# Prompt indexer scores contract over all 128 partitions: query tile held twice, single-buffered, with one load semaphore and a halved Relu

A Trainium2 kernel in raw Bass, reviewed for correctness before it was run.

## The reference

~~~python
import math
import jax, jax.numpy as jnp
from jax import lax
import numpy as np
D_MODEL = 1024
BATCH = 1
SEQ = 2048
DEPTH = 1
DEC_BATCH = 8
DEC_SEQ = 8
PAST_LEN = 4096
PAGE_SIZE = 128
HEAD_DIM = 64
ATTN_WIDTH = D_MODEL // 2
N_HEADS = ATTN_WIDTH // HEAD_DIM
N_KV_HEADS = 2
Q_PER_KV = N_HEADS // N_KV_HEADS
KV_WIDTH = N_KV_HEADS * HEAD_DIM
N_IDX_HEADS = 4
IDX_DIM = 64
TOPK_MAX = 256
Q_BLOCK = 128
ROPE_THETA = 10000.0
SSM_WIDTH = D_MODEL - ATTN_WIDTH
SSM_GROUP = 16
N_SSM_GROUPS = SSM_WIDTH // SSM_GROUP
SSM_STATE = 64
DT_MIN = 1e-3
DT_MAX = 1e-1
D_FF = 4 * D_MODEL
RMS_EPS = 1e-6
NEG = -1e30
OFF_Q = 0
OFF_K = OFF_Q + ATTN_WIDTH
OFF_V = OFF_K + KV_WIDTH
OFF_QI = OFF_V + KV_WIDTH
OFF_KI = OFF_QI + N_IDX_HEADS * IDX_DIM
OFF_WI = OFF_KI + IDX_DIM
OFF_U = OFF_WI + N_IDX_HEADS
IN_WIDTH = OFF_U + SSM_WIDTH
kernel_name = 'hymba_dsa_s5_decoder_step'
def rmsnorm(x, g):
    xf = x.astype(jnp.float32)
    y = xf * lax.rsqrt(jnp.mean(xf * xf, axis=-1, keepdims=True) + RMS_EPS)
    return (y * g.astype(jnp.float32)).astype(x.dtype)
def rope(x, pos):
    half = x.shape[-1] // 2
    inv = ROPE_THETA ** (-jnp.arange(half, dtype=jnp.float32) / half)
    ang = pos.astype(jnp.float32)[:, None] * inv[None, :]
    cos = jnp.cos(ang)[None, :, None, :]
    sin = jnp.sin(ang)[None, :, None, :]
    xf = x.astype(jnp.float32)
    x1, x2 = xf[..., :half], xf[..., half:]
    return jnp.concatenate([x1 * cos - x2 * sin, x1 * sin + x2 * cos], axis=-1).astype(x.dtype)
def mixer_inputs(x, pos, g_pre, w_in):
    B, T, _ = x.shape
    proj = rmsnorm(x, g_pre) @ w_in
    q = rope(proj[..., OFF_Q:OFF_K].reshape(B, T, N_HEADS, HEAD_DIM), pos)
    k = rope(proj[..., OFF_K:OFF_V].reshape(B, T, N_KV_HEADS, HEAD_DIM), pos)
    v = proj[..., OFF_V:OFF_QI].reshape(B, T, N_KV_HEADS, HEAD_DIM)
    qi = rope(proj[..., OFF_QI:OFF_KI].reshape(B, T, N_IDX_HEADS, IDX_DIM), pos)
    ki = rope(proj[..., OFF_KI:OFF_WI].reshape(B, T, 1, IDX_DIM), pos)[:, :, 0]
    wi = proj[..., OFF_WI:OFF_U]
    u = proj[..., OFF_U:]
    return q, k, v, qi, ki, wi, u
def indexer_topk(qi, wi, ki, q_pos, topk):
    s = jnp.einsum('bqhd,bld->bqhl', qi.astype(jnp.float32), ki.astype(jnp.float32)) * (IDX_DIM ** -0.5)
    score = jnp.einsum('bqhl,bqh->bql', jax.nn.relu(s), wi.astype(jnp.float32)) * (N_IDX_HEADS ** -0.5)
    key_pos = jnp.arange(ki.shape[1], dtype=jnp.int32)
    admissible = key_pos[None, :] <= q_pos[:, None]
    score = jnp.where(admissible[None], score, -jnp.inf)
    _, idx = lax.top_k(score, topk)
    valid = idx <= q_pos[None, :, None]
    return idx, valid
def sparse_attend(q, kg, vg, valid):
    B, Q = q.shape[:2]
    qg = q.reshape(B, Q, N_KV_HEADS, Q_PER_KV, HEAD_DIM).astype(jnp.float32)
    logits = jnp.einsum('bqngd,bqknd->bqngk', qg, kg.astype(jnp.float32)) * (HEAD_DIM ** -0.5)
    logits = jnp.where(valid[:, :, None, None, :], logits, NEG)
    p = jax.nn.softmax(logits, axis=-1)
    o = jnp.einsum('bqngk,bqknd->bqngd', p, vg.astype(jnp.float32))
    return o.reshape(B, Q, ATTN_WIDTH).astype(q.dtype)
def dsa_prompt(q, k, v, qi, ki, wi):
    B, T = q.shape[:2]
    nb = T // Q_BLOCK
    topk = min(TOPK_MAX, T // 4)
    take = jax.vmap(lambda rows, ids: rows[ids])
    def to_blocks(a):
        return jnp.moveaxis(a.reshape((B, nb, Q_BLOCK) + a.shape[2:]), 1, 0)
    def one_block(args):
        qb, qib, wib, start = args
        q_pos = start + jnp.arange(Q_BLOCK, dtype=jnp.int32)
        idx, valid = indexer_topk(qib, wib, ki, q_pos, topk)
        return sparse_attend(qb, take(k, idx), take(v, idx), valid)
    starts = jnp.arange(nb, dtype=jnp.int32) * Q_BLOCK
    out = lax.map(one_block, (to_blocks(q), to_blocks(qi), to_blocks(wi), starts))
    return jnp.moveaxis(out, 0, 1).reshape(B, T, ATTN_WIDTH)
def gather_paged(pool, new, idx, page_table):
    DB = idx.shape[0]
    n_pages = page_table.shape[1]
    past_len = n_pages * PAGE_SIZE
    page = jnp.minimum(idx // PAGE_SIZE, n_pages - 1)
    phys = jnp.take_along_axis(page_table, page.reshape(DB, -1), axis=1).reshape(idx.shape)
    past_rows = pool[phys, idx % PAGE_SIZE]
    new_rows = jax.vmap(lambda rows, ids: rows[ids])(new, jnp.clip(idx - past_len, 0, new.shape[1] - 1))
    in_past = (idx < past_len).reshape(idx.shape + (1,) * (past_rows.ndim - 3))
    return jnp.where(in_past, past_rows, new_rows)
def s5_scan(u, h0_re, h0_im, lam_re, lam_im, log_dt, b_re, b_im, c_re, c_im, d_skip):
    B, T, _ = u.shape
    uf = u.astype(jnp.float32).reshape(B, T, N_SSM_GROUPS, SSM_GROUP)
    dt = jnp.exp(log_dt.astype(jnp.float32))[:, None]
    lr, li = lam_re.astype(jnp.float32), lam_im.astype(jnp.float32)
    mag = jnp.exp(lr * dt)
    ar, ai = mag * jnp.cos(li * dt), mag * jnp.sin(li * dt)
    den = lr * lr + li * li
    cr = ((ar - 1.0) * lr + ai * li) / den
    ci = (ai * lr - (ar - 1.0) * li) / den
    br, bi = b_re.astype(jnp.float32), b_im.astype(jnp.float32)
    bbr = cr[..., None] * br - ci[..., None] * bi
    bbi = cr[..., None] * bi + ci[..., None] * br
    bu_re = jnp.einsum('gpc,btgc->btgp', bbr, uf)
    bu_im = jnp.einsum('gpc,btgc->btgp', bbi, uf)
    h0r, h0i = h0_re.astype(jnp.float32), h0_im.astype(jnp.float32)
    bu_re = bu_re.at[:, 0].add(ar * h0r - ai * h0i)
    bu_im = bu_im.at[:, 0].add(ar * h0i + ai * h0r)
    a_re = jnp.broadcast_to(ar, (1, T, N_SSM_GROUPS, SSM_STATE))
    a_im = jnp.broadcast_to(ai, (1, T, N_SSM_GROUPS, SSM_STATE))
    def combine(e1, e2):
        a1r, a1i, b1r, b1i = e1
        a2r, a2i, b2r, b2i = e2
        return (a1r * a2r - a1i * a2i, a1r * a2i + a1i * a2r,
                a2r * b1r - a2i * b1i + b2r, a2r * b1i + a2i * b1r + b2i)
    _, _, hr, hi = lax.associative_scan(combine, (a_re, a_im, bu_re, bu_im), axis=1)
    y = (jnp.einsum('gcp,btgp->btgc', c_re.astype(jnp.float32), hr)
         - jnp.einsum('gcp,btgp->btgc', c_im.astype(jnp.float32), hi)
         + d_skip.astype(jnp.float32).reshape(N_SSM_GROUPS, SSM_GROUP) * uf)
    return y.reshape(B, T, SSM_WIDTH), hr[:, -1], hi[:, -1]
def glu_out(y, w_glu, b_glu, dtype):
    z = jax.nn.gelu(y)
    gate = jax.nn.sigmoid(z @ w_glu.astype(jnp.float32) + b_glu.astype(jnp.float32))
    return (z * gate).astype(dtype)
def residual_block(x, a_o, s_o, w_out, g_post, g_ffn_pre, w_up, w_down, g_ffn_post):
    mix = jnp.concatenate([a_o, s_o], axis=-1) @ w_out
    x = x + rmsnorm(mix, g_post)
    hdn = jnp.square(jax.nn.relu(rmsnorm(x, g_ffn_pre) @ w_up))
    return x + rmsnorm(hdn @ w_down, g_ffn_post)
def setup_inputs(seed: int = 0) -> dict:
    key = jax.random.key(seed)
    ks = jax.random.split(key, 32)
    n_pages = PAST_LEN // PAGE_SIZE
    n_used = DEC_BATCH * n_pages
    n_phys = n_used + max(1, n_used // 4)
    nrm = jax.random.normal
    f32 = jnp.float32
    page_table = jax.random.permutation(ks[0], n_phys)[:n_used].reshape(DEC_BATCH, n_pages).astype(jnp.int32)
    log_dt = jax.random.uniform(ks[1], (DEPTH, N_SSM_GROUPS), f32, math.log(DT_MIN), math.log(DT_MAX))
    lam_im = (jnp.pi * jnp.arange(SSM_STATE, dtype=f32))[None, None, :] + 0.01 * nrm(ks[2], (DEPTH, N_SSM_GROUPS, SSM_STATE), f32)
    return {
        'x_prompt': nrm(ks[3], (BATCH, SEQ, D_MODEL), f32),
        'x_sample': nrm(ks[4], (DEC_BATCH, DEC_SEQ, D_MODEL), f32),
        'cache_k': nrm(ks[5], (DEPTH, n_phys, PAGE_SIZE, N_KV_HEADS, HEAD_DIM), f32),
        'cache_v': nrm(ks[6], (DEPTH, n_phys, PAGE_SIZE, N_KV_HEADS, HEAD_DIM), f32),
        'cache_kidx': nrm(ks[7], (DEPTH, n_phys, PAGE_SIZE, IDX_DIM), f32),
        'state_ssm_re': 0.5 * nrm(ks[8], (DEPTH, DEC_BATCH, N_SSM_GROUPS, SSM_STATE), f32),
        'state_ssm_im': 0.5 * nrm(ks[9], (DEPTH, DEC_BATCH, N_SSM_GROUPS, SSM_STATE), f32),
        'page_table': page_table,
        'norm_mix_pre': 1.0 + 0.05 * nrm(ks[10], (DEPTH, D_MODEL), f32),
        'w_in': nrm(ks[11], (DEPTH, D_MODEL, IN_WIDTH), f32) * D_MODEL ** -0.5,
        'lambda_re': -0.5 + 0.01 * nrm(ks[12], (DEPTH, N_SSM_GROUPS, SSM_STATE), f32),
        'lambda_im': lam_im,
        'log_dt': log_dt,
        'b_re': nrm(ks[13], (DEPTH, N_SSM_GROUPS, SSM_STATE, SSM_GROUP), f32) * (2 * SSM_GROUP) ** -0.5,
        'b_im': nrm(ks[14], (DEPTH, N_SSM_GROUPS, SSM_STATE, SSM_GROUP), f32) * (2 * SSM_GROUP) ** -0.5,
        'c_re': nrm(ks[15], (DEPTH, N_SSM_GROUPS, SSM_GROUP, SSM_STATE), f32) * (2 * SSM_STATE) ** -0.5,
        'c_im': nrm(ks[16], (DEPTH, N_SSM_GROUPS, SSM_GROUP, SSM_STATE), f32) * (2 * SSM_STATE) ** -0.5,
        'd_skip': nrm(ks[17], (DEPTH, SSM_WIDTH), f32),
        'w_glu': nrm(ks[18], (DEPTH, SSM_WIDTH, SSM_WIDTH), f32) * SSM_WIDTH ** -0.5,
        'b_glu': 0.01 * nrm(ks[19], (DEPTH, SSM_WIDTH), f32),
        'w_out': nrm(ks[20], (DEPTH, ATTN_WIDTH + SSM_WIDTH, D_MODEL), f32) * (ATTN_WIDTH + SSM_WIDTH) ** -0.5,
        'norm_mix_post': 1.0 + 0.05 * nrm(ks[21], (DEPTH, D_MODEL), f32),
        'norm_ffn_pre': 1.0 + 0.05 * nrm(ks[22], (DEPTH, D_MODEL), f32),
        'w_up': nrm(ks[23], (DEPTH, D_MODEL, D_FF), f32) * D_MODEL ** -0.5,
        'w_down': nrm(ks[24], (DEPTH, D_FF, D_MODEL), f32) * D_FF ** -0.5,
        'norm_ffn_post': 1.0 + 0.05 * nrm(ks[25], (DEPTH, D_MODEL), f32),
    }
def reference(x_prompt, x_sample, cache_k, cache_v, cache_kidx, state_ssm_re, state_ssm_im, page_table,
              norm_mix_pre, w_in, lambda_re, lambda_im, log_dt, b_re, b_im, c_re, c_im, d_skip,
              w_glu, b_glu, w_out, norm_mix_post, norm_ffn_pre, w_up, w_down, norm_ffn_post):
    past_len = page_table.shape[1] * PAGE_SIZE
    dec_b, dec_t = x_sample.shape[0], x_sample.shape[1]
    pos_p = jnp.arange(x_prompt.shape[1], dtype=jnp.int32)
    pos_s = past_len + jnp.arange(dec_t, dtype=jnp.int32)
    topk_s = min(TOPK_MAX, (past_len + dec_t) // 4)
    hp, hs = x_prompt, x_sample
    kp_l, vp_l, kip_l, srp_l, sip_l = [], [], [], [], []
    ks_l, vs_l, kis_l, srs_l, sis_l = [], [], [], [], []
    for l in range(DEPTH):
        ssm_w = (lambda_re[l], lambda_im[l], log_dt[l], b_re[l], b_im[l], c_re[l], c_im[l], d_skip[l])
        tail = (w_out[l], norm_mix_post[l], norm_ffn_pre[l], w_up[l], w_down[l], norm_ffn_post[l])
        q, k, v, qi, ki, wi, u = mixer_inputs(hp, pos_p, norm_mix_pre[l], w_in[l])
        a_o = dsa_prompt(q, k, v, qi, ki, wi)
        h0 = jnp.zeros((hp.shape[0], N_SSM_GROUPS, SSM_STATE), jnp.float32)
        y_ssm, hr, hi = s5_scan(u, h0, h0, *ssm_w)
        s_o = glu_out(y_ssm, w_glu[l], b_glu[l], hp.dtype)
        hp = residual_block(hp, a_o, s_o, *tail)
        kp_l.append(k); vp_l.append(v); kip_l.append(ki); srp_l.append(hr); sip_l.append(hi)
        q, k, v, qi, ki, wi, u = mixer_inputs(hs, pos_s, norm_mix_pre[l], w_in[l])
        ki_past = cache_kidx[l][page_table].reshape(dec_b, past_len, IDX_DIM)
        ki_all = jnp.concatenate([ki_past, ki.astype(ki_past.dtype)], axis=1)
        idx, valid = indexer_topk(qi, wi, ki_all, pos_s, topk_s)
        kg = gather_paged(cache_k[l], k, idx, page_table)
        vg = gather_paged(cache_v[l], v, idx, page_table)
        a_o = sparse_attend(q, kg, vg, valid)
        y_ssm, hr, hi = s5_scan(u, state_ssm_re[l], state_ssm_im[l], *ssm_w)
        s_o = glu_out(y_ssm, w_glu[l], b_glu[l], hs.dtype)
        hs = residual_block(hs, a_o, s_o, *tail)
        ks_l.append(k); vs_l.append(v); kis_l.append(ki); srs_l.append(hr); sis_l.append(hi)
    return (hp, hs,
            jnp.stack(kp_l), jnp.stack(vp_l), jnp.stack(kip_l), jnp.stack(srp_l), jnp.stack(sip_l),
            jnp.stack(ks_l), jnp.stack(vs_l), jnp.stack(kis_l), jnp.stack(srs_l), jnp.stack(sis_l))
_drawn_inputs = setup_inputs
def setup_inputs(seed=0):
    import zlib
    import numpy as np
    out = dict(_drawn_inputs(seed))
    spreads = {}
    factors = {'lambda_re': 4.195, 'b_glu': 8.0}
    for name, (base, spread) in spreads.items():
        noise = np.random.default_rng([zlib.crc32(name.encode()), seed]).standard_normal(out[name].shape)
        drawn = base * np.exp(spread * noise) if base else spread * noise
        out[name] = __import__('jax').numpy.asarray(drawn.astype(out[name].dtype))
    for name, factor in factors.items():
        out[name] = (out[name] * factor).astype(out[name].dtype)
    return out
~~~

## The kernel before

This version passed the check below.

Parts that the change does not touch are left out, as marked.

~~~python
from contextlib import ExitStack
import numpy as np
import concourse.bass as bass
from concourse import mybir
from concourse.alu_op_type import AluOpType as ALU
ACT = mybir.ActivationFunctionType
AX = mybir.AxisListType
F32 = mybir.dt.float32
F32R = mybir.dt.float32r
I32 = mybir.dt.int32
BF16 = mybir.dt.bfloat16
I8 = mybir.dt.int8
P = 128
D = 1024
KD = D // P
SEQ = 2048
NPT = SEQ // P
NT = NPT + 1
NTOK = NT * P
DECB, DECT = 8, 8
NS = DECB * DECT
PAST = 4096
PAGE = 128
NPAGE = PAST // PAGE
HD = 64
NH, NKV, NIH = 8, 2, 4
QPK = NH // NKV
TOPK = 256
OFF_K, OFF_V, OFF_QI, OFF_KI, OFF_WI, OFF_U, IN_W = 512, 640, 768, 1024, 1088, 1092, 1604
BANKS = ((0, 512), (512, 768), (768, 1092), (1092, 1604))
G, GC, SS = 32, 16, 64
GP = G // 2
CH = 8
NCH = NTOK // CH
NCP = SEQ // CH
NCU = NCP + DECB
DFF = 4096
EPS = 1e-6
PI2_HI = 6.28125
PI2_LO = float(2 * np.pi - PI2_HI)
ROUND = 1.5 * 2.0 ** 23
DT, MAG, TH, K1, K2, RS, RC, SIN, COS, AR, AI, DEN, CR, CI, X, Y_, W_, R8, PR, PI_, NAI = range(21)
NEG = -1e30
# ... lines 44 to 53 left out
def project_inputs(nc, A, ident, out_ok, stored, par):
    with ExitStack() as ctx:
        sb = lambda n, s, d=F32: ctx.enter_context(nc.sbuf_tensor(n + "_sb1", s, d))
        sem = lambda n: ctx.enter_context(nc.semaphore(n))
        R = {n: sb(n, s) for n, s in (("kiT", [P, NTOK]), ("V", [P, NT, P]), ("wi", [P, NT, NIH]))}
# ... lines 59 to 85 left out
        pp = [ctx.enter_context(nc.psum_tensor(f"pp{j}", [P, 512], F32)) for j in range(4)]
        pt = [ctx.enter_context(nc.psum_tensor(f"pt{j}", [P, 4, P], F32)) for j in range(2)]
# ... lines 88 to 101 left out
        with nc.Block() as block:
            def store_tile(sp, t):
# ... lines 104 to 107 left out
                sp.dma_start(A[ko][a:a + m, :], qk[0:m, s, 8:10, :]).then_inc(out_ok[s], 16)
                sp.dma_start(A[io][a:a + m, :], qi[0:m, s, 4, :]).then_inc(out_ok[s], 16)
                sp.wait_ge(pr_ok, 4 * t + 4)
                sp.dma_start(A[vo][a:a + m, :], pr[0:m, s, OFF_V:OFF_QI]).then_inc(out_ok[s], 16)
# ... lines 112 to 115 left out
                for n, z, k in (("qh_d", qh, "kh_d"), ("ql_d", ql, "kl_d")):
                    sp.dma_start(A[n][t], z[:, s].bitcast(F32)).then_inc(out_ok[s], 16)
                    sp.dma_start(A[k][:, cols], (kh if k == "kh_d" else kl)[:, s].bitcast(F32)).then_inc(out_ok[s], 16)
                sp.dma_start(A["qi_d"][t], qiT[:, s]).then_inc(out_ok[s], 16)
            def store_keys(sp, a, b):
                sp.wait_ge(te_ok, 4 * b)
                sp.wait_ge(copied, b)
                sp.dma_start(A["kiT_d"][:, a * P:b * P], R["kiT"][:, a * P:b * P]).then_inc(stored, 16)
                sp.dma_start(A["V_d"][:, a:b], R["V"][:, a:b]).then_inc(stored, 16)
            def load_tile(sp, t):
# ... lines 126 to 130 left out
            def _(sp):
# ... lines 132 to 161 left out
                for i in range(2):
                    sp.wait_ge(out_ok[i], 144 * ((NT - i + 1) // 2))
                sp.dma_start(A["qi_s_d"], qi[0:NS, (NT - 1) % 2]).then_inc(stored, 16)
                sp.wait_ge(stored, 16 * 9)
            @block.scalar
            def _(act):
# ... lines 168 to 177 left out
                def evacuate(t):
# ... lines 179 to 185 left out
                    for j, (a, b) in enumerate(BANKS):
                        act.wait_ge(proj_ok, 4 * t + j + 1)
                        act.activation(pr[:, t % 2, a:b], pp[j][:, 0:b - a], ACT.Copy,
                                       scale=rstd[:, t:t + 1]).then_inc(pr_ok, 1)
                def keep_transposes(t):
                    act.wait_ge(tr_ok, 2 * t + 1)
# ... lines 192 to 196 left out
                    act.activation(qiT[:, t % 2], pt[1][:, 1:3, :], ACT.Copy).then_inc(te_ok, 1)
                    act.activation(R["kiT"][:, t * P:(t + 1) * P], pt[1][:, 3, :], ACT.Copy).then_inc(te_ok, 1)
                    if t == NT - 1:
                        act.activation(q_s[:], pt[0][:], ACT.Copy).then_inc(te_ok, 1)
# ... lines 201 to 206 left out
                for t in range(NT):
# ... lines 208 to 212 left out
                    if t == 4:
                        act.wait_ge(par.ld, 16 * len(par.NAMES))
                        act.activation(par.S(DT), par.tile["log_dt"][:], ACT.Exp).then_inc(dt_ok, 1)
                    elif t == 6:
# ... lines 217 to 222 left out
            def _(dve):
# ... lines 224 to 244 left out
                def angles():
                    dve.wait_ge(dt_ok, 1)
                    dve.wait_ge(par.ld, 16 * len(par.NAMES))
                    c.up(dve.tensor_tensor(S(X), lamr[:], S(DT), ALU.mult))
                    tt(S(TH), lami[:], S(DT), ALU.mult)
# ... lines 250 to 319 left out
            def _(pool):
                for t in range(NT):
# ... lines 322 to 334 left out
                    if t >= 2:
                        pool.wait_ge(tr_ok, 2 * (t - 1))
                        pool.wait_ge(out_ok[s], 144 * (t // 2))
                    pool.tensor_tensor(qi[:, s, 0:5], t3[:], t4[:], ALU.add).then_inc(ropei, 1)
                    pool.tensor_tensor(qi[:, s, 5], t3[:, 4], t4[:, 4], ALU.add).then_inc(ropei, 1)
            @block.tensor
            def _(pe):
# ... lines 342 to 408 left out
class Parameters:
    NAMES = ("lam_re", "lam_im", "log_dt", "b_re", "b_im", "c_re", "c_im", "d_skip")
    AT = (0, 5 * (NT - 4), 9 * (NT - 4), 9 * (NT - 4) + 28, 186, DECB * NPAGE)
    def __init__(self, nc, A, ctx, room):
        sb = lambda n, s, d=F32: room.enter_context(nc.sbuf_tensor(n + "_par", s, d))
# ... lines 414 to 416 left out
        self.ld, self.pages_ld, self.keys_sp, self.keys_pool, self.z_pool, *self.kic_ld = (
            ctx.enter_context(nc.semaphore(n)) for n in ("par_ld", "pages_ld", "keys_sp", "keys_pool", "z_pool", "kic_ld0", "kic_ld1", "kic_ld2"))
# ... lines 419 to 421 left out
    def gather_keys(self, eng, numbers, got):
        A = self.A
# ... lines 424 to 431 left out
def state_space(nc, A, ident, fin_st, par):
    NSC = 2 * DECB
    CT, AT = (P, P, NSC), (0, P, 2 * P)
    NALL = 2 * P + NSC
    HG = GP // 2
    BT_END, W0_END, KT_END, Y = 32, 48, 56, 72
    with ExitStack() as ctx:
        sb = lambda n, s, d=F32: ctx.enter_context(nc.sbuf_tensor(n + "_sb2", s, d))
        sem = lambda n: ctx.enter_context(nc.semaphore(n))
        br, bi, cr, ci, dsk = (par.tile[n] for n in ("b_re", "b_im", "c_re", "c_im", "d_skip"))
        T = sb("T", [P, 2, GP, P])
# ... lines 443 to 450 left out
        MT = sb("MT", [P, G, CH * GC])
# ... lines 452 to 454 left out
        H = sb("H", [P, 2, GP, NALL])
# ... lines 456 to 458 left out
        U = [z.rearrange("p (j c) -> p j c", j=CH) for z in (flat(MT[:]), flat(H[:, 1])[:, 0:4096], mix[:, 4096:8192])]
        Ur = [wf[:, 0:4096], wf[:, 4096:8192], T[:].rearrange("p k g n -> p (k g n)")]
        BA = mix[:, 0:4096]
# ... lines 462 to 464 left out
        YT = w[:].rearrange("p a b g n -> p (a b g) n")
        KT = flat(H[:, 0])[0:GC, 0:G * P].rearrange("p (g m) -> p g m", g=G)
        room = lambda k, a, m: [flat(H[:, k])[:, a + GP * m * i:a + GP * m * (i + 1)].rearrange("p (g n) -> p g n", g=GP) for i in range(4)]
        ps = [ctx.enter_context(nc.psum_tensor(f"ps{j}", [P, 512], F32)) for j in range(8)]
# ... lines 469 to 706 left out
def blend(nc, A, ident, par):
    NG, NU, KQ = 4, DFF // P, 2
    ND = NU // KQ
    RING = 3
    nt = lambda g: 4 + (g == NG - 1)
    BITS, UPPER = 32, 19
    LOWER = BITS - UPPER
    CHOICE = 6
    TICKS = max(UPPER + 1, LOWER + CHOICE)
    BIG = 2.0 ** 100
    TINY = 2.0 ** -126
    NEXT = 2.0 ** -24 * (1 + 2.0 ** -23)
# ... lines 719 to 723 left out
    SELECT = ((2, 3), (4, 5, 6, 7), (8, 9, 10, 11), (12, 13, 14, 15))
    ATTEND = tuple(tuple(range(4 * s, 4 * s + 4)) for s in range(4))
# ... lines 726 to 738 left out
    KC = 512
    PPC, NC, NK, NPAIR = KC // PAGE, PAST // KC, PAST + DECT, DECB // 2
    CUT = 2064
# ... lines 742 to 748 left out
    BLOCKS = ((0, 64), (64, 64), (128, 64), (192, 64), (256, 2 * DECB))
    N_GATE = 4 * len(BLOCKS)
    SAMPLE = ("SQ", "SI", "SF", "SC", "SS", "SE", "SV", "SO", "GL")
    def feed_units(g):
        T = nt(g)
# ... lines 754 to 910 left out
    SRING = 4
# ... lines 912 to 932 left out
    head_at = {n: x for x, n in head_no.items()}
    last_bank = lambda n: turn_no["p", *head_at[n], banks(head_at[n][0]) - 1]
    x2_d = nc.dram_tensor("x2_d", (NT, P, D), F32).ap()
    m_d = nc.dram_tensor("m_d", (NPT, P, SEQ), BF16).ap()
    with ExitStack() as ctx:
        KB = 1024
        SIDE = 44 * KB + 256
        MAIN = 128 * KB
        KS = ctx.enter_context(nc.sbuf_tensor("KS_sb", [P, NKV, SEQ], F32R))
        R = {n: ctx.enter_context(nc.sbuf_tensor(n + "_sb", s, F32)) for n, s in (
            ("kT_s", [P, NS]), ("kiT", [P, NTOK]), ("V", [P, NPT, P]), ("wi", [P, NT, NIH]))}
        base = nc.sbuf_base
        base += -base % 64
        ctx.enter_context(nc.sbuf_tensor("arena", [P, (SIDE + MAIN + 2048 + 64) // 4], F32))
# ... lines 947 to 952 left out
        X = [place_at(f"x_{n}", [P, KD, 512], F32R) for n in ("hi", "lo")]
        H = place_at("h", [P, 8 * 512], F32R)
        DN = place_at("dn", [P, 8 * 512], F32R)
        UP = place_at("up", [P, 4 * D], F32R)
        raw = place_at("raw", [P, 4, D])
        acc4 = place_at("acc", [P, 4, D])
        hr = place_at("hr", [P, 2, 512])
        part = place_at("part", [P, 2, 512])
        gbuf = place_at("gbuf", [P, D])
        xs = place_at("xs", [P, D])
        assert at[0] <= base + MAIN
        ssum, mean, root, rs = (place_at(n, [P, n_stat]) for n in ("ssum", "mean", "root", "rs"))
        newton = place_at("newton", [P, 8])
        side = at[0] + (-at[0] % 64)
        at[0] = side
        qi = place_at("qi", [P, 2, 2, P])
        relu = place_at("relu", [P, 2, 1024])
        score = place_at("score", [P, 3, SEQ])
        junk_a, junk_v = place_at("junk_a", [P, SEQ], I8, SEQ), place_at("junk_v", [P, SEQ], BF16)
        tie = place_at("tie", [P, SEQ], BF16)
        trial, turn, count = place_at("trial", [P, 3], I32), place_at("turn", [P, 2], I32), place_at("count", [P, 2])
        best = place_at("best", [P, 6])
        end_s = at[0]
        at[0] = side
        qh, ql = place_at("qh", [P, NKV, QPK, P], F32R), place_at("ql", [P, QPK, P], F32R)
        mk = place_at("mk", [P, 2, SEQ], BF16)
        prob = place_at("prob", [P, 2, SEQ])
        pT = place_at("pT", [P, 3, 4, P])
# ... lines 981 to 988 left out
        XS, HS = place_at("xs_both", [P, KD, P], F32R), place_at("hs", [P, 4, P], F32R)
        xs_part = lambda z: XS[:, :, NS * z:NS * z + NS]
        pairs, fold = place_at("pairs", [P, 2, P]), place_at("fold", [P, NS])
        FS = place_at("fs", [P, 2, KD, P], F32R)
# ... lines 993 to 995 left out
        SLOTS = 9
# ... lines 997 to 1013 left out
        scount, sboth, sbest = place_at("scount", [NS, 2]), place_at("sboth", [NS, 1]), place_at("sbest", [NS, 6])
        qid = place_at("qid", [NS, NIH, 2, HD])
        qiS = place_at("qiS", [P, DECB, NIH, DECT])
        wcol, sel, wsel = place_at("wcol", [P, 2]), place_at("sel", [P, 2, NS]), place_at("wsel", [P, 2, NS])
# ... lines 1018 to 1063 left out
        sem = lambda n: ctx.enter_context(nc.semaphore(n + "_b"))
        pst = lambda n, s: ctx.enter_context(nc.psum_tensor(n, s, F32))
        ring = [pst(f"r{i}", [P, 512]) for i in range(RING)]
        sc = [pst(f"sc{i}", [P, 512]) for i in range(2)]
        tr = [pst(f"tr{i}", [P, 512]) for i in range(2)]
        po = pst("po", [P, NH, HD])
        sring = [*sc, *tr]
        raw_ld, wo_ld = [sem(f"raw_ld{i}_") for i in range(4)], [sem(f"wo_ld{i}_") for i in range(8)]
        hi_ok, lo_ok, ring_full, free_act, free_dve = (sem(x) for x in ("hi_ok", "lo_ok", "ring_full", "free_act", "free_dve"))
        free = {"act": free_act, "dve": free_dve}
        f_ld, f_hi, f_lo = [sem("f_ld0_"), sem("f_ld1_")], sem("f_hi"), sem("f_lo")
        sq_ok, h_hi_ok, h_lo_ok, add_pool, fold_ok = (sem(x) for x in ("sq_ok", "h_hi_ok", "h_lo_ok", "add_pool", "fold_ok"))
        ss_ok, mean_ok, root_ok, rs_ok, newt = (sem(x) for x in ("ss_ok", "mean_ok", "root_ok", "rs_ok", "newt"))
        mixn_ok, res_ok, xn_ok, x_hi_ok, yn_ok, y_ok = (sem(x) for x in ("mixn_ok", "res_ok", "xn_ok", "x_hi_ok", "yn_ok", "y_ok"))
        x_ld, gp_ld, gb_ld, x2_ld = [sem("x_ld0_"), sem("x_ld1_")], sem("gp_ld"), sem("gb_ld"), sem("x2_ld")
        x2_st, y_st = [sem(f"x2_st{i}_") for i in range(5)], [sem(f"y_st{i}_") for i in range(5)]
        qi_ld, mask_st = [sem("qi_ld0_"), sem("qi_ld1_")], [sem("mask_st0_"), sem("mask_st1_")]
        s_full, s_free, comb_ok, causal_ok, trial_ok, count_ok, mask_ok, own = (
            sem(x) for x in ("s_full", "s_free", "comb_ok", "causal_ok", "trial_ok", "count_ok", "mask_ok", "own"))
        q_ld, m_ld = [sem("q_ld0_"), sem("q_ld1_")], [sem("m_ld0_"), sem("m_ld1_")]
        sc_full, sc_free, nmx_ok, prob_ok, tr_full, tr_free, pT_used, o_ok, mz_ok = (
            sem(x) for x in ("sc_full", "sc_free", "nmx_ok", "prob_ok", "tr_full", "tr_free", "pT_used", "o_ok", "mz_ok"))
        aT_st = [sem("aT_st0_"), sem("aT_st1_")]
        spt_ld, ss_ld, kic_ld, kv_ld = sem("spt_ld"), sem("ss_ld"), par.kic_ld, [[sem(f"kv_ld{i}_{b}_") for i in range(SLOTS)] for b in range(2)]
        dup_ok, wsel_ok, qiS_ok, sc_ready, rl_ok, wt_full, wt_ok = (sem(x) for x in ("dup_ok", "wsel_ok", "qiS_ok", "sc_ready", "rl_ok", "wt_full", "wt_ok"))
        strial_ok, scount_ok, sprep, ss_full, ss_free, snmx_ok, sprob_ok = (
            sem(x) for x in ("strial_ok", "scount_ok", "sprep", "ss_full", "ss_free", "snmx_ok", "sprob_ok"))
        smask_ok = sem("smask_ok")
        st_full, st_free, sv_ok, so2_ok, aTs_ok, aTs_st = (sem(x) for x in ("st_full", "st_free", "sv_ok", "so2_ok", "aTs_ok", "aTs_st"))
# ... lines 1093 to 1105 left out
        by_queue = {"sp": [(0, p) for p in range(PPC - 1)], "pool": [(1, p) for p in range(PPC - 1)], "act": [(b, PPC - 1) for b in range(2)]}
        fetched = [len(by_queue["sp"]) + len(by_queue["act"]), len(by_queue["pool"])]
        def load_pages(eng, i, queue):
            r, c = divmod(i, NC)
# ... lines 1110 to 1114 left out
        def sample_loads(eng, queue, u):
# ... lines 1116 to 1122 left out
            elif u[0] == "SF" and N_GATE + 2 <= u[1] < N_GATE + 8:
                for i in range(2):
                    eng.wait_ge(so_st[i], 64 * ((len(BLOCKS) + 1 - i) // 2))
                load_pages(eng, u[1] - N_GATE - 1, queue)
            elif u[0] == "SC" and u[1] == CHOICE - 1:
# ... lines 1128 to 1136 left out
        with nc.Block() as block:
            @block.sync
            def _(sp):
# ... lines 1140 to 1166 left out
                def feed_part(u):
                    kind, g = u[0], u[1] if len(u) > 1 else 0
                    if kind == "B":
                        sp.wait_ge(aTs_st, 16)
                    for x in loads_at[u]:
                        load(x)
                    if kind == "B":
                        for i in range(2):
                            sp.wait_ge(so_st[i], 64 * ((len(BLOCKS) + 1 - i) // 2))
                        load_features(0, 0)
                    for f, i in feats_at[u]:
# ... lines 1178 to 1199 left out
                        for i in tiles_of(g):
                            dst = UP[:, i * D:(i + 1) * D].bitcast(F32) if i < 4 else xs[:]
                            if i == 4:
                                sp.wait_ge(res_ok, last_tile(g))
                            sp.dma_start(dst, x2_d[tile0(g) + i]).then_inc(x2_ld, 16)
                    if kind == "E" and u[3] == 4:
                        i = u[2]
                        t = tile0(g) + i
                        sp.wait_ge(y_ok, t + 1)
                        dst, src = (A["y_p"][t * P:(t + 1) * P, :], acc(i)) if t < NPT else (A["y_s"], acc(i)[0:NS, :])
                        sp.dma_start(dst, src).then_inc(y_st[i], 16)
                def load_index(t):
                    n = turn_s[t]
                    if n >= 2:
                        sp.wait_ge(s_full, n_index[t])
                    sp.dma_start(qi[:, n % 2], A["qi_d"][t]).then_inc(qi_ld[n % 2], 16)
                n_index, seen = {}, []
                for ts in SELECT:
                    for t in ts:
                        seen.append(t)
                        n_index[t] = index_bank[seen[-3], NIH - 1, banks(seen[-3]) - 1] + 1 if len(seen) > 2 else 0
                def load_query(t, kv):
                    if t:
                        sp.wait_ge(sc_full, score_no[t - 1, QPK * kv + QPK - 1, banks(t - 1) - 1] + 1)
                    rows = slice(HD * kv, HD * kv + HD)
                    for z in range(2):
                        sp.dma_start(qh[HD * z:HD * z + HD, kv].bitcast(F32), A["qh_d"][t, rows]).then_inc(q_ld[kv], 16)
                    sp.dma_start(ql[rows].bitcast(F32), A["ql_d"][t, rows]).then_inc(q_ld[kv], 16)
                def load_mask(t):
                    if t < first:
                        return
                    if t >= 2:
                        sp.wait_ge(sc_free, score_no[t - 2, NH - 1, banks(t - 2) - 1] + 1)
                    n = turn_s[t]
                    sp.wait_ge(mask_st[n % 2], 16 * (n // 2 + 1))
                    sp.dma_start(mk[:, t % 2, 0:width(t)], m_d[t, :, 0:width(t)]).then_inc(m_ld[t % 2], 16)
                first = SELECT[0][0]
                def store_output(t):
                    sp.wait_ge(tr_free, turn_no["o", t] + 1)
                    sp.dma_start(A["a_d"][t], aT[:, t % 2]).then_inc(aT_st[t % 2], 16)
                def select_part(s, p, k):
                    ts = SELECT[s]
                    if p == 0 and k == 0:
                        if s:
                            for i in range(2):
                                sp.wait_ge(aT_st[i], 16 * 2 * s)
                        load_index(ts[0])
                        load_index(ts[1])
                    if 1 <= p and k == 0 and p + 1 < len(ts):
                        load_index(ts[p + 1])
                    if p >= 2 and k == LOWER + CHOICE - 1:
                        t = ts[p - 2]
                        n = turn_s[t]
                        sp.wait_ge(mask_ok, n + 1)
                        sp.dma_start(m_d[t, :, 0:width(t)], tie[:, 0:width(t)]).then_inc(mask_st[n % 2], 16)
                def attend_step(s, j):
                    if j > 0 and (s, j) in bank_of and bank_of[s, j][1:] == (0, 0):
                        if bank_of[s, j][0] % 4 < 3:
                            load_mask(bank_of[s, j][0] + 1)
                    if (s, j + ahead(s)) in bank_of:
                        t, h, b = bank_of[s, j + ahead(s)]
# ... lines 1261 to 1266 left out
                for z in range(2):
                    sp.dma_start(qid[:, :, z, :], A["qi_s_d"][:, 0:NIH, :]).then_inc(dup_ok, 16)
                sp.dma_start(R["kiT"][:], A["kiT_d"]).then_inc(ki_ld, 16)
                sp.dma_start(R["wi"][:], A["wi_all_d"]).then_inc(ki_ld, 16)
                sp.dma_start(sel[:], A["sel"]).then_inc(ss_ld, 16)
# ... lines 1272 to 1281 left out
                def load_keys():
                    for kv in range(NKV):
                        own_half, other = slice(HD * kv, HD * kv + HD), slice(HD - HD * kv, 2 * HD - HD * kv)
                        sp.dma_start(KS[own_half, kv].bitcast(F32), A["kh_d"][own_half, 0:SEQ]).then_inc(kv_res, 16)
                        sp.dma_start(KS[other, kv].bitcast(F32), A["kl_d"][own_half, 0:SEQ]).then_inc(kv_res, 16)
# ... lines 1287 to 1301 left out
                for u in plan:
# ... lines 1303 to 1324 left out
                    elif u[0] == "AB":
                        n = len([t for ts in SELECT[:u[1] + 1] for t in ts])
                        for i in range(2):
                            sp.wait_ge(mask_st[i], 16 * (n // 2))
                        for kv in range(NKV):
                            load_query(4 * u[1], kv)
# ... lines 1331 to 1340 left out
            def _(pe):
# ... lines 1342 to 1365 left out
                def go_up(g, j):
# ... lines 1367 to 1378 left out
                    for k in range(KD):
                        c = slice(k * P, (k + 1) * P)
                        for n, (wt, y) in enumerate(((hi, X[0]), (hi, X[1]), (lo, X[0]))):
                            mm = pe.matmul(x[:], wt[:, c], y[:, k], start=k == n == 0, stop=(k, n) == (KD - 1, 2))
# ... lines 1383 to 1396 left out
                def go_down(g, m, r):
                    pe.wait_ge(lo_ok, split_no["d", g, 2 * m + 1])
                    pe.wait_ge(h_lo_ok, hid_done(g, 2 * m + 1))
                    for h, i in down_banks(g)[2 * r:2 * r + 2]:
                        x = bank(("D", g, m, h, i))
                        tok, col = slice(i * P, (i + 1) * P), slice(512 * h, 512 * h + 512)
                        for c in range(KQ):
                            hi, lo = dn(m, c)
# ... lines 1405 to 1408 left out
                                continue
                            a, b = hid(2 * m + c, 0)
                            for n, (f, w) in enumerate(((a, hi), (a, lo), (b, hi))):
                                mm = pe.matmul(x[:], f[:, tok], w[:, col], start=c == n == 0, stop=(c, n) == (KQ - 1, 2))
                        mm.then_inc(ring_full, 1)
                def index(s, p, k):
                    ts = SELECT[s]
                    if p >= len(ts) or k % piece_step(p) or k // piece_step(p) >= len(pieces(ts[p])):
                        return
                    t = ts[p]
                    h, u = pieces(t)[k // piece_step(p)]
                    n = turn_s[t]
                    pe.wait_ge(qi_ld[n % 2], 16 * (n // 2 + 1))
                    rows = slice(HD * (h % 2), HD * (h % 2) + HD)
                    for b in range(2 * u, min(2 * u + 2, banks(t))):
                        i = index_bank[t, h, b]
                        wait(pe, s_free, i - SRING + 1)
                        w = part_w(width(t), 512, b)
                        pe.matmul(sring[i % SRING][:, 0:w], qi[rows, n % 2, h // 2, :], R["kiT"][rows, 512 * b:512 * b + w],
                                  start=True, stop=True).then_inc(s_full, 1)
                def scores(t, h, b):
                    kv, a = divmod(h, QPK)
                    if a == b == 0:
                        pe.wait_ge(q_ld[kv], 48 * (t + 1))
                    rows = slice(HD * kv, HD * kv + HD)
                    i, w = score_no[t, h, b], part_w(width(t), 512, b)
                    wait(pe, sc_free, i - 1)
                    cols = slice(512 * b, 512 * b + w)
                    pe.matmul(sc[i % 2][:, 0:w], qh[:, kv, a, :], KS[:, kv, cols], start=True, stop=False)
                    pe.matmul(sc[i % 2][:, 0:w], ql[rows, a, :], KS[rows, kv, cols], start=False, stop=True).then_inc(sc_full, 1)
                def turn_bank(key):
                    n = turn_no[key]
# ... lines 1441 to 1595 left out
            def _(act):
# ... lines 1597 to 1618 left out
                def behind(u):
# ... lines 1620 to 1634 left out
                    elif kind == "U":
                        g, j = u[1:]
                        for b in range(nb(u)):
# ... lines 1638 to 1640 left out
                            s, x = (hr[:, j % 2, :], x[:]) if b == 0 else (hrs[:], x[:, 0:2 * NS].rearrange("p (c t) -> p c t", c=2))
                            act.activation(s, x, ACT.Relu).then_inc(free_act, 1)
                    elif kind == "D":
                        g, m, r = u[1:]
# ... lines 1645 to 1670 left out
                def feed_part(u):
                    kind, g = u[0], u[1] if len(u) > 1 else 0
                    behind(before[u])
                    for x in splits_at[u]:
# ... lines 1675 to 1695 left out
                def count_upper(t, i):
                    n = turn_s[t]
                    if i == 0:
                        act.wait_ge(causal_ok, n + 1)
# ... lines 1700 to 1702 left out
                def select_part(s, p, k):
                    ts = SELECT[s]
                    if 1 <= p <= len(ts) and k < UPPER:
                        count_upper(ts[p - 1], k)
                    if p < len(ts) and k % piece_step(p) == 0 and k // piece_step(p) < len(pieces(ts[p])):
                        t = ts[p]
                        h, u = pieces(t)[k // piece_step(p)]
                        r = piece_no[t, h, u]
                        wait(act, comb_ok, r - 2)
                        for b in range(2 * u, min(2 * u + 2, banks(t))):
                            i, w = index_bank[t, h, b], part_w(width(t), 512, b)
                            act.wait_ge(s_full, i + 1)
                            act.activation(relu[:, r % 2, 512 * (b - 2 * u):512 * (b - 2 * u) + w], sring[i % SRING][:, 0:w],
                                           ACT.Relu).then_inc(s_free, 1)
                def keep_output(t):
                    n = turn_no["o", t]
                    wait(act, aT_st[t % 2], 16 * (t // 2))
                    act.wait_ge(tr_full, n + 1)
                    act.activation(aT[:, t % 2], tr[n % 2][:].rearrange("p (f q) -> p f q", q=P), ACT.Copy).then_inc(tr_free, 1)
                def keep_prob(t, h, b):
                    i, j = turn_no["p", t, h, b], prob_no[t, h, b]
                    wait(act, pT_used, j - 2)
                    m = min(4, t + 1 - 4 * b)
                    act.wait_ge(tr_full, i + 1)
                    act.activation(pT[:, j % 3, 0:m, :], tr[i % 2][:, 0:m * P].rearrange("p (k q) -> p k q", q=P),
                                   ACT.Copy).then_inc(tr_free, 1)
                def raise_scores(t, h):
                    n = head_no[t, h]
                    act.wait_ge(nmx_ok, n + 1)
                    act.activation(prob[:, n % 2, 0:width(t)], prob[:, n % 2, 0:width(t)], ACT.Exp, bias=nmx[:, n % 2:n % 2 + 1],
                                   scale=HD ** -0.5, accum_out=rsum[:, t % 2, h:h + 1]).then_inc(prob_ok, 1)
                def attend_step(s, j):
                    if (s, j - 1) in bank_of:
# ... lines 1736 to 1740 left out
                def sample_part(u):
                    if u[0] == "SQ":
                        act.wait_ge(sc_ready, 1)
                        act.activation(qiS[:].rearrange("p b h t -> p h b t"),
                                       ring[2][:, 0:NIH * NS].rearrange("p (h b t) -> p h b t", h=NIH, t=DECT), ACT.Copy).then_inc(qiS_ok, 1)
                    elif u[0] == "SI" and u[1] <= NC:
                        c = u[1]
# ... lines 1748 to 1750 left out
                        for k in range(2):
                            act.activation(rl[:, (2 * c + k) % 4, 0:m], ring[k][:, 0:m], ACT.Relu).then_inc(rl_ok, 1)
                    elif u[0] == "SF" and u[1] < BITS:
                        act.wait_ge(strial_ok, u[1] + 1)
                        act.activation(sjunk_a[:], smask[:, 0:CUT], ACT.Sign, bias=strial[:].bitcast(F32), scale=-1.0,
                                       accum_out=scount[:, 0:1]).then_inc(scount_ok, 1)
                    elif u[0] == "GL":
# ... lines 1758 to 1761 left out
                    elif u[0] == "SE":
                        act.wait_ge(snmx_ok, u[1] + 1)
                        act.activation(sprob[:], sprob[:], ACT.Exp, bias=snmx[:], scale=HD ** -0.5, accum_out=srsum[:]).then_inc(sprob_ok, 1)
                    elif u[0] == "SV" and 0 <= u[2] - 1 <= NC:
                        r, c = u[1], u[2] - 1
# ... lines 1767 to 1773 left out
                    elif u[0] == "SO" and u[2] == 2:
                        r = u[1]
                        act.wait_ge(st_full, (NC + 2) * (r + 1))
                        for par in range(2):
                            for b in range(2):
                                rows, tok = slice(HD * par, HD * par + HD), (2 * r + b) * DECT
                                src = ring[0][rows, b * 64:b * 64 + 64].rearrange("p (f a t) -> p f a t", a=2, t=DECT)[:, :, par, :]
                                act.activation(aTs[rows, :, tok:tok + DECT], src, ACT.Copy).then_inc(aTs_ok, 1)
                for u in plan:
                    if u[0] in SAMPLE:
# ... lines 1784 to 1792 left out
            def _(pool):
# ... lines 1794 to 1844 left out
                def select_part(s, p, k):
                    ts = SELECT[s]
                    if p < len(ts) and k == (len(pieces(ts[p])) - 1) * piece_step(p) + 1:
                        t = ts[p]
                        pool.wait_ge(comb_ok, piece_no[t, NIH - 1, halves(t) - 1])
                        causal(score[:, turn_s[t] % 3, :], t, causal_ok)
                def sample_part(u):
# ... lines 1852 to 1860 left out
                    if u == ("SI", NC):
# ... lines 1862 to 1866 left out
                        for n in range(NKV):
                            rows = slice(HD * n, HD * n + HD)
                            pool.tensor_copy(qz[rows, :, n], q16[rows, :, 0:NS].rearrange("p a (b t) -> p b a t", t=DECT)).then_inc(sprep, 1)
                        pool.wait_ge(sprep, 5)
                for u in plan:
# ... lines 1872 to 1884 left out
            def _(dve):
# ... lines 1886 to 1926 left out
                def mean_square(u):
# ... lines 1928 to 1930 left out
                    dve.tensor_scalar(mean[:, z], ssum[:, z], 1.0 / D, EPS, ALU.mult, ALU.add).then_inc(mean_ok, 1)
                def scale(u, weight, done):
                    x, i = norm_of(u), u[2]
                    z = slice(col_of[x], col_of[x] + 1)
# ... lines 1935 to 1961 left out
                def combine(t, h, u):
                    r = piece_no[t, h, u]
                    w0, w = 1024 * u, part_w(width(t), 1024, u)
                    s = score[:, turn_s[t] % 3, w0:w0 + w]
                    dve.wait_ge(s_free, index_bank[t, h, min(2 * u + 2, banks(t)) - 1] + 1)
                    x, wi = relu[:, r % 2, 0:w], R["wi"][:, t, h:h + 1]
                    if h == 0:
# ... lines 1969 to 1991 left out
                def choose(t, part):
# ... lines 1993 to 1997 left out
                    if part == 0:
                        wait(dve, mask_st[(n + 1) % 2], 16 * ((n + 1) // 2))
                        c.step(dve.scalar_tensor_tensor(out=z(1), in0=found, scalar=-1.0, in1=found, op0=ALU.mult, op1=ALU.max))
                        c.step(dve.scalar_tensor_tensor(out=z(0), in0=z(1), scalar=TINY, in1=found, op0=ALU.is_ge, op1=ALU.mult))
# ... lines 2002 to 2022 left out
                def select_part(s, p, k):
                    ts = SELECT[s]
                    n = len(ts)
                    if 1 <= p <= n and 1 <= k <= UPPER:
                        t = ts[p - 1]
                        dve.wait_ge(count_ok, UPPER * turn_s[t] + k)
                        settle(0, t, BITS - k)
                    if p >= 2 and k < LOWER:
# ... lines 2031 to 2041 left out
                def output(t):
                    dve.wait_ge(prob_ok, head_no[t, NH - 1] + 1)
                    c.step(dve.reciprocal(rinv[:], rsum[:, t % 2, :]))
                    dve.wait_ge(pT_used, prob_no[t, NH - 1, banks(t) - 1] + 1)
                    if t >= 2:
                        dve.wait_ge(tr_full, turn_no["o", t - 2] + 1)
# ... lines 2048 to 2119 left out
                def sample_part(u):
# ... lines 2121 to 2149 left out
                    elif u[0] == "SO" and u[2] == 0:
# ... lines 2151 to 2154 left out
                        for k in range(4):
                            rows, n = slice(32 * k, 32 * k + 32), k % 2
                            for z in range(2):
                                dve.tensor_scalar(o2[rows, z, :], ring[2][rows, HD * n:HD * n + HD], srinv[rows, :], None, ALU.mult).then_inc(so2_ok, 1)
                dve.wait_ge(ki_ld, 32)
                for u in plan:
# ... lines 2161 to 2168 left out
def hybrid_layer(nc, A):
    A = dict(A)
    A["u_d"] = nc.dram_tensor("u_d", (NTOK, G * GC), F32).ap()
    for n in ("qh_d", "ql_d"):
        A[n] = nc.dram_tensor(n, (NT, P, 4, P), F32).ap()
    for n in ("kh_d", "kl_d"):
        A[n] = nc.dram_tensor(n, (P, NTOK), F32).ap()
    A["q_s_d"] = nc.dram_tensor("q_s_d", (P, 4, P), F32).ap()
    A["kT_s_d"] = nc.dram_tensor("kT_s_d", (P, NS), F32).ap()
    qi_d = nc.dram_tensor("qi_d", (NT, P, 2 * P), F32).ap()
    A["wi_d"] = nc.dram_tensor("wi_d", (NS, NIH), F32).ap()
    A["a_d"] = nc.dram_tensor("a_d", (NT, P, 4, P), F32).ap()
    A["so_d"] = nc.dram_tensor("so_d", (NT, P, 4, P), F32).ap()
    A["kidx_d"] = nc.dram_tensor("kidx_d", (PAST // 1024, P, DECB, 512), F32).ap()
    for n, shape in (("kiT", (P, NTOK)), ("V", (P, NT, P)), ("wi_all", (P, NT, NIH))):
        A[n + "_d"] = nc.dram_tensor(n + "_d", shape, F32).ap()
    A["z_d"] = nc.dram_tensor("z_d", (4, P, CH, NCP + 2 * DECB), F32).ap()
    A["qi_s_d"] = nc.dram_tensor("qi_s_d", (NS, NIH + 2, HD), F32).ap()
    with ExitStack() as ctx:
        ident = ctx.enter_context(nc.sbuf_tensor("ident_sb", [P, P], F32))
        ident_ld, stored, fin_st, *out_ok = (ctx.enter_context(nc.semaphore(n)) for n in ("ident_ld", "stored", "fin_st", "out_ok0", "out_ok1"))
# ... lines 2190 to 2200 left out
_OUTS = {"y_p": (SEQ, D), "y_s": (NS, D), "k_p": (SEQ, NKV * HD), "v_p": (SEQ, NKV * HD), "ki_p": (SEQ, HD),
         "hp_re": (P, GP), "hp_im": (P, GP), "k_s": (NS, NKV * HD), "v_s": (NS, NKV * HD), "ki_s": (NS, HD),
         "hs_re": (P, GP, DECB), "hs_im": (P, GP, DECB)}
def _layout(a):
# ... lines 2205 to 2209 left out
    pos = np.concatenate([np.arange(SEQ), np.tile(PAST + np.arange(DECT), P // DECT)]).astype(f)
# ... lines 2211 to 2223 left out
    return {
# ... lines 2225 to 2237 left out
        "sel": sel.reshape(P, 2, NS), "rep": rep.reshape(NS, DECB, NS), "newmask": np.tile(newmask, (DECB, 1)),
# ... lines 2239 to 2241 left out
        "g_post": np.tile(a["norm_mix_post"][0], (P, 1)), "g_ffn": np.tile(a["norm_ffn_post"][0], (P, 1)),
        "g_ffn_pre": np.tile(a["norm_ffn_pre"][0], (P, 1)),
    }
def kernel(**inputs):
# ... lines 2246 to 2249 left out
    args = {n: nc.dram_tensor(n, a.shape, mybir.dt.from_np(a.dtype), kind="ExternalInput").ap() for n, a in arrays.items()}
    args.update({n: nc.dram_tensor(n, shape, F32, kind="ExternalOutput").ap() for n, shape in _OUTS.items()})
# ... lines 2252 to 2261 left out
~~~

## The change

The prompt indexer's matmuls used only the 64 partitions that held one head's query. The new version keeps each head's transposed query in both partition halves, matching the key tensor that already holds its keys twice. One full-height matmul then gives twice the score, and the ScalarE Relu restores it with `scale=0.5`. The buffer keeps its size by dropping double buffering, so the next tile's query is fetched as soon as the current tile's last index matmul has finished.

~~~diff
--- before.py
+++ after.py
@@ -964,9 +964,9 @@
         ssum, mean, root, rs = (place_at(n, [P, n_stat]) for n in ("ssum", "mean", "root", "rs"))
         newton = place_at("newton", [P, 8])
         side = at[0] + (-at[0] % 64)
         at[0] = side
-        qi = place_at("qi", [P, 2, 2, P])
+        qi = place_at("qi", [P, NIH, P])
         relu = place_at("relu", [P, 2, 1024])
         score = place_at("score", [P, 3, SEQ])
         junk_a, junk_v = place_at("junk_a", [P, SEQ], I8, SEQ), place_at("junk_v", [P, SEQ], BF16)
         tie = place_at("tie", [P, SEQ], BF16)
@@ -1076,9 +1076,9 @@
         ss_ok, mean_ok, root_ok, rs_ok, newt = (sem(x) for x in ("ss_ok", "mean_ok", "root_ok", "rs_ok", "newt"))
         mixn_ok, res_ok, xn_ok, x_hi_ok, yn_ok, y_ok = (sem(x) for x in ("mixn_ok", "res_ok", "xn_ok", "x_hi_ok", "yn_ok", "y_ok"))
         x_ld, gp_ld, gb_ld, x2_ld = [sem("x_ld0_"), sem("x_ld1_")], sem("gp_ld"), sem("gb_ld"), sem("x2_ld")
         x2_st, y_st = [sem(f"x2_st{i}_") for i in range(5)], [sem(f"y_st{i}_") for i in range(5)]
-        qi_ld, mask_st = [sem("qi_ld0_"), sem("qi_ld1_")], [sem("mask_st0_"), sem("mask_st1_")]
+        qi_ld, mask_st = sem("qi_ld"), [sem("mask_st0_"), sem("mask_st1_")]
         s_full, s_free, comb_ok, causal_ok, trial_ok, count_ok, mask_ok, own = (
             sem(x) for x in ("s_full", "s_free", "comb_ok", "causal_ok", "trial_ok", "count_ok", "mask_ok", "own"))
         q_ld, m_ld = [sem("q_ld0_"), sem("q_ld1_")], [sem("m_ld0_"), sem("m_ld1_")]
         sc_full, sc_free, nmx_ok, prob_ok, tr_full, tr_free, pT_used, o_ok, mz_ok = (
@@ -1208,17 +1208,17 @@
                         sp.wait_ge(y_ok, t + 1)
                         dst, src = (A["y_p"][t * P:(t + 1) * P, :], acc(i)) if t < NPT else (A["y_s"], acc(i)[0:NS, :])
                         sp.dma_start(dst, src).then_inc(y_st[i], 16)
                 def load_index(t):
-                    n = turn_s[t]
-                    if n >= 2:
-                        sp.wait_ge(s_full, n_index[t])
-                    sp.dma_start(qi[:, n % 2], A["qi_d"][t]).then_inc(qi_ld[n % 2], 16)
+                    wait(sp, s_full, n_index[t])
+                    for z in range(2):
+                        for h in range(2):
+                            sp.dma_start(qi[HD * z:HD * z + HD, h::2], A["qi_d"][t, HD * h:HD * h + HD]).then_inc(qi_ld, 16)
                 n_index, seen = {}, []
                 for ts in SELECT:
                     for t in ts:
                         seen.append(t)
-                        n_index[t] = index_bank[seen[-3], NIH - 1, banks(seen[-3]) - 1] + 1 if len(seen) > 2 else 0
+                        n_index[t] = index_bank[seen[-2], NIH - 1, banks(seen[-2]) - 1] + 1 if len(seen) > 1 else 0
                 def load_query(t, kv):
                     if t:
                         sp.wait_ge(sc_full, score_no[t - 1, QPK * kv + QPK - 1, banks(t - 1) - 1] + 1)
                     rows = slice(HD * kv, HD * kv + HD)
@@ -1243,10 +1243,9 @@
                         if s:
                             for i in range(2):
                                 sp.wait_ge(aT_st[i], 16 * 2 * s)
                         load_index(ts[0])
-                        load_index(ts[1])
-                    if 1 <= p and k == 0 and p + 1 < len(ts):
+                    if p + 1 < len(ts) and k == len(pieces(ts[p])) * piece_step(p):
                         load_index(ts[p + 1])
                     if p >= 2 and k == LOWER + CHOICE - 1:
                         t = ts[p - 2]
                         n = turn_s[t]
@@ -1417,15 +1416,14 @@
                         return
                     t = ts[p]
                     h, u = pieces(t)[k // piece_step(p)]
                     n = turn_s[t]
-                    pe.wait_ge(qi_ld[n % 2], 16 * (n // 2 + 1))
-                    rows = slice(HD * (h % 2), HD * (h % 2) + HD)
+                    pe.wait_ge(qi_ld, 64 * (n + 1))
                     for b in range(2 * u, min(2 * u + 2, banks(t))):
                         i = index_bank[t, h, b]
                         wait(pe, s_free, i - SRING + 1)
                         w = part_w(width(t), 512, b)
-                        pe.matmul(sring[i % SRING][:, 0:w], qi[rows, n % 2, h // 2, :], R["kiT"][rows, 512 * b:512 * b + w],
+                        pe.matmul(sring[i % SRING][:, 0:w], qi[:, h, :], R["kiT"][:, 512 * b:512 * b + w],
                                   start=True, stop=True).then_inc(s_full, 1)
                 def scores(t, h, b):
                     kv, a = divmod(h, QPK)
                     if a == b == 0:
@@ -1712,9 +1710,9 @@
                         for b in range(2 * u, min(2 * u + 2, banks(t))):
                             i, w = index_bank[t, h, b], part_w(width(t), 512, b)
                             act.wait_ge(s_full, i + 1)
                             act.activation(relu[:, r % 2, 512 * (b - 2 * u):512 * (b - 2 * u) + w], sring[i % SRING][:, 0:w],
-                                           ACT.Relu).then_inc(s_free, 1)
+                                           ACT.Relu, scale=0.5).then_inc(s_free, 1)
                 def keep_output(t):
                     n = turn_no["o", t]
                     wait(act, aT_st[t % 2], 16 * (t // 2))
                     act.wait_ge(tr_full, n + 1)
~~~

## The check

The check is the build for the chip, then a run in the instruction-level simulator with its race detector on. The run must end, and the outputs must be finite and agree with the reference within bounds. The ways it can end:

A. it passes
B. a data race: two accesses to the same memory (SBUF, PSUM or DRAM) that nothing orders, a PSUM bank conflict among them
C. a semaphore race: a wait that different increments can meet, or an increment or clear that is not ordered with a wait and can change what the wait sees
D. deadlock or hang: instructions wait on each other for ever, whether the build finds the cycle, the simulator stops, or the run times out
E. NaN or inf turns up in an output or on the way
F. wrong values: finite, but they differ from the reference by more than the check allows
G. a read of memory that was never written or still holds another tile's data, or an access out of bounds
H. the build refuses the kernel: no space, an operand or instruction that the hardware rules do not allow, or a check of the builder such as low-precision accumulation
I. the chip stops the program with an error

## The review, before the run

**Layout of the query copy.** The projection stores `qiT[:, s]`, so row 64·(h%2)+d, column block h//2 holds head h; the old matmul read it that way. The new load sends rows `HD * h:HD * h + HD` to `qi[HD * z:HD * z + HD, h::2]`. For h=0 the blocks land in heads 0 and 2, for h=1 in heads 1 and 3, and z makes the second copy. All 4 heads × 128 partitions are written, so nothing is unwritten when `qi[:, h, :]` is read.

**Keys.** `R["kiT"]` comes from transposing `qi[:, s, 4]` and `qi[:, s, 5]`, both `t3[:,4]+t4[:,4]`. The halves are therefore equal. The old code already read either half over the same columns.

**Space.** [P,2,2,P] and [P,4,P] are both 2048 bytes per partition. Nothing placed after `qi` moves.

**Reuse of the single buffer.** `n_index` now names the previous tile's last bank (`seen[-2]`, head 3, last bank) plus one. SP waits for that on `s_full`, which each index matmul raises at completion. All reads of the old query therefore precede the overwrite. Across stages `qi` shares bytes with `qh`: the `aT_st` waits before `load_index(ts[0])` still cover the earlier attention reads. The `mask_st` waits at "AB" cover the index reads before `qh` is refilled.

**Counts on `qi_ld`.** Four DMAs of 16 make 64 per tile, and PE waits for `64 * (n + 1)`, up to 896 for 14 tiles. Tile n+1's loads cannot be issued before PE has passed tile n's wait and finished its matmuls. Increments of two tiles are never in flight together, so one semaphore is enough.

**The four destinations.** They are disjoint, though h=0 and h=1 interleave on the same partitions. The existing `qid[:, :, z, :]` loads interleave two unordered DMAs likewise and passed, so exact footprints appear to be compared.

**Does every load get issued?** This place deserves the least trust, because `piece_step` and the plan's tick range are not shown. Each stage loads `ts[0]` at p=0, k=0. Later tiles load at `k == len(pieces(ts[p])) * piece_step(p)`.

- For p≥1 DVE needs k up to `UPPER` = 19, so there are 20 ticks. Pool must reach `(len - 1) * step + 1`, and with 8 pieces that limits step to 2. The load then falls at k=16 at most, inside the range.
- For p=0 with step 1, the load tick equals Pool's `causal` tick, which must exist.
- - Step 2 with exactly 2·len ticks at p=0 would lose the load, leaving PE waiting for ever. That would be odd, since p=0 has no counting work to spread around.

**New SP stall.** SP now waits for work PE starts at most one step earlier in the plan. That work depends on loads and mask stores placed earlier in SP's order: the previous mask store is at k=18 of the preceding p. No cycle is visible. `wait(sp, s_full, 0)` for the first tile is harmless, since the helper is already called with negative numbers such as `r - 2`.

**Build.** Operands are fp32 [128,128] and [128,≤512], one PSUM bank, `start=True, stop=True`. The stepped slice gives [64,2,128]. The source is either that shape or [64,256], which is the same relation as before on the hidden `A["qi_d"]` view. A strict shape check remains a small doubt. No shown use of the old `qi_ld` list remains.

**Numerics.** Halving is exact, and every prompt index bank passes through the changed Relu. The 128-term sum may round differently in the last bits, so a near-tie at rank 256 could flip. The previous version carried comparable rounding, and one swapped key of 256 is a small effect. The sample path uses `qid`, `qiS` and its own `rl` Relu without the new scale, and it is untouched.

Chances: A 0.84, B 0.02, C 0.01, D 0.05, E 0.005, F 0.03, G 0.01, H 0.03, I 0.005.

Forecast: A

## The result

The version passed the check. It also gave the right result on a Trainium2 chip.

## Which parts matter

Each of these was run through the same check:

- the change without its part at lines 1212 to 1220 (from `n = turn_s[t]`) of the kernel before: was refused by the build ("AssertionError: in_.size() = 32768, out.size() = 16384 in_.shape = (128, 2, 128), out.shape = (128, 128) /   line 1138, in blend: @block.sync /   line 1323, in _: select_part(*u[1:])")

## Why

The change trades two query buffers, in which each head sits on 64 rows, for one buffer that holds each head in both partition halves. It is safe only if four things hold together: the new load fills the whole buffer, each load waits for the last reader, every load is issued, and the doubled sum is treated the same way for all heads and keys of a query.

**Shape and coverage.** One run left out the part that rewrites `load_index` and `n_index`. The build refused it with `in_.shape = (128, 2, 128), out.shape = (128, 128)`. The source `A["qi_d"][t]` is therefore seen as 128 rows by two head pairs by 128 tokens. The new source `A["qi_d"][t, HD * h:HD * h + HD]` is [64, 2, 128], as is `qi[HD * z:HD * z + HD, h::2]`. With h=0 the two column blocks go to heads 0 and 2, with h=1 to heads 1 and 3, and z repeats them. All 4 heads by 128 partitions are written. Writing `h:h + 2` instead of `h::2` would keep the shape but misplace heads (not run).

**Overwriting the only copy.** `n_index` now takes `seen[-2]`, the previous tile, where the old code took `seen[-3]`. SP waits in `wait(sp, s_full, n_index[t])` for that tile's last index bank, and each matmul raises `s_full` when it completes. Keeping `seen[-3]` with a single buffer could have let the load overwrite a query that PE was still reading (not run).

**The semaphore.** Four DMAs of 16 add 64 per tile, and PE waits in `pe.wait_ge(qi_ld, 64 * (n + 1))`. `SELECT` holds 2 + 4 + 4 + 4 = 14 tiles, so the last value is 896. The next tile's DMAs follow the previous tile's last matmul, which itself followed that tile's full 64. Increments of two tiles are never outstanding together, so a wait cannot be met by the wrong ones. A wait of 16 or 48 per tile would have broken this (not run).

**The place of the load.** SP runs in order, so a wait placed too early would also hold back whatever SP must load next. PE issues the last index piece of tile p at `k = (len - 1) * piece_step`. The next load stands at `k == len(pieces(ts[p])) * piece_step(p)`, which is `piece_step` ticks later in the plan. The awaited work thus comes before the waiter in code order. At the old place, k == 0 of step p, SP would have waited for matmuls later in the plan, while PE might need weights that SP had not yet reached. That would be a possible deadlock (not run). The condition must also come true for every tile that has a successor in its stage. A missed load would leave PE waiting on `qi_ld`, and the passing run ended, so none was missed.

**The values.** `kiT` holds the keys in both halves, so the 128-row product is twice the 64-row one. `ACT.Relu, scale=0.5` gives back the original size, since halving is exact apart from very small numbers. All heads and banks of the prompt go through this one activation. Halving only some heads would change their weight in the score (not run). Halving none would double every score alike, which need not change the ranking, so the passing run does not show that the factor is needed (not run).

**Not settled.** The one run with a part left out stopped at a shape check, so it says nothing about ordering, tick placement or scaling. Those rest on reading the code and on the whole version having passed. No timing was shown, so the gain is not shown either.

## On a chip

The chip run gave the right result, so no fault showed on silicon for this input; one right run does not by itself rule out a fault that depends on timing. The hazard to look for here is a wait on a shared semaphore that partly landed DMAs can meet: the Trainium skill, in "DMA: Bandwidth & Descriptors", says two DMAs in flight on one semaphore can fill each other's count. In the code, the wait for all 64 increments before the next tile's loads start guards against this.

## The review in hindsight

The forecast was right. What decided it was reading the reuse wait as "the previous tile's last bank", the count of 64 per tile up to 896, and the argument that SP waits only for work earlier in the plan.

The step named as least trustworthy, "Does every load get issued?", was the right place to look, and it was worked with numbers. The run that ended closes it.

"A strict shape check remains a small doubt" was proper caution. The run with a part left out shows the source as (128, 2, 128), so the slices have equal shapes.

Two smaller points could be sharper. Within a stage the wait is for work `piece_step(p)` ticks earlier, which "at most one step earlier" leaves vague; the first load of a later stage waits for the last tile of the stage before, which lies further back in the plan. The numerics section also did not remark that a factor of two common to all scores leaves their order alone, so the `scale=0.5` matters less for the selection than its uniform use does.

## What to carry to other kernels

When a double buffer becomes a single one, move three things together: the wait must cover the completion of the immediately preceding user's last read, the semaphore target must count every DMA of every fill so far that raises that semaphore, and the load must stand where its wait does not hold back anything that the awaited work needs, as here, after the awaited work in the plan. Check as well that the issuing condition comes true for every tile. Check the source's view against the destination slice: here the build refused the old load against the new buffer, but a shape check does not test ordering or placement of the data.
